# A change to a kernel

A Trainium2 kernel in Tile. Each change is traced through the code before it is run; then its result is given, and at the end why.

## The inputs

From the reference program:

~~~python
D_MODEL = 1024
BATCH = 1
SEQ = 1024
DEPTH = 1
DEC_BATCH = 8
DEC_SEQ = 8
PAST_LEN = 256
PAGE_SIZE = 128
D_RNN = D_MODEL
N_LRU_BLOCKS = 8
LRU_BLOCK = D_RNN // N_LRU_BLOCKS
LRU_CONV_W = 4
LRU_C = 8.0
N_HEADS = 8
HEAD_DIM = D_MODEL // (2 * N_HEADS)
V_DIM = 2 * HEAD_DIM
QK_WIDTH = N_HEADS * 2 * HEAD_DIM
V_WIDTH = N_HEADS * V_DIM
Q_BLOCK = 128
N_MEM = 256
MEM_HEADS = 4
MEM_HEAD_DIM = D_MODEL // MEM_HEADS
MEM_WIDTH = MEM_HEADS * MEM_HEAD_DIM
N_BRANCH = 3
D_FF = 3 * D_MODEL
FFN_CONV_W = 3
RMS_EPS = 1e-6
NEG_INF = -1e30
IN_SPLITS = (D_RNN, D_RNN, QK_WIDTH, QK_WIDTH, V_WIDTH, MEM_WIDTH, N_BRANCH * D_MODEL)
IN_WIDTH = sum(IN_SPLITS)
kernel_name = "hawk_diffattn_memxattn_convffn_step"
_first_inputs = setup_inputs
_narrow_inputs = setup_inputs
~~~

The reference program's inputs, by name, type and shape:

~~~text
x_prompt: float32 [1, 1024, 1024]
x_sample: float32 [8, 8, 1024]
mem_prompt: float32 [1, 256, 1024]
cache_k: float32 [1, 20, 128, 8, 2, 64]
cache_v: float32 [1, 20, 128, 8, 128]
page_table: int32 [8, 2]
cache_mem_k: float32 [1, 8, 256, 4, 256]
cache_mem_v: float32 [1, 8, 256, 4, 256]
state_lru_h: float32 [1, 8, 1024]
state_lru_conv: float32 [1, 8, 3, 1024]
state_ffn_conv: float32 [1, 8, 2, 6144]
g_pre_mix: float32 [1, 1024]
w_in: float32 [1, 1024, 9216]
w_lru_conv: float32 [1, 4, 1024]
b_lru_conv: float32 [1, 1024]
w_rg_a: float32 [1, 8, 128, 128]
b_rg_a: float32 [1, 1024]
w_rg_i: float32 [1, 8, 128, 128]
b_rg_i: float32 [1, 1024]
lru_lambda: float32 [1, 1024]
lambda_q1: float32 [1, 64]
lambda_k1: float32 [1, 64]
lambda_q2: float32 [1, 64]
lambda_k2: float32 [1, 64]
g_subln: float32 [1, 128]
g_mem: float32 [1, 1024]
w_mem_kv: float32 [1, 1024, 2048]
w_br_lru: float32 [1, 1024, 1024]
w_br_attn: float32 [1, 1024, 1024]
w_br_mem: float32 [1, 1024, 1024]
w_out: float32 [1, 1024, 1024]
g_post_mix: float32 [1, 1024]
g_pre_ffn: float32 [1, 1024]
w_up: float32 [1, 1024, 6144]
w_ffn_conv: float32 [1, 3, 6144]
b_ffn_conv: float32 [1, 6144]
w_down: float32 [1, 3072, 1024]
g_post_ffn: float32 [1, 1024]
~~~

## The kernel

This version passes the check below. Parts that the changes do not touch are left out, as marked.

~~~python
from collections import deque
from contextlib import ExitStack
import concourse.bass as bass
import concourse.tile as tile
from concourse import mybir
from concourse._compat import with_exitstack
F32 = mybir.dt.float32
F32R = mybir.dt.float32r
I32 = mybir.dt.int32
AF = mybir.ActivationFunctionType
ALU = mybir.AluOpType
AX = mybir.AxisListType.X
D = 1024
NC = 8
TP = 1024
TS = 64
T = TP + TS
NB = 8
NH = 8
NMH = 4
NFF = 24
GROUPS = ((0, 384), (384, 384), (768, 320))
EPS = 1e-6
NEG = -1e30
LAM_INIT = 0.8 - 0.6 * 1.0
SLOT = 1088
NSLOT = 42
NFG = 4
PRAW = 3
PSP = 2
PRT = 2
LX2 = 3
LX1 = 0
OS = (2, 3, 4, 4, 4)
TB = 10
RA = (1.7, 0.9)
RV = (1.7, 0.9)
RC = (1.6, 1.4)
RG = (1.0, 2.0)
RH = (1.5, 1.5)
SUM = 3
BC = 5
NY1 = 1
AVL = 6
LT = 3
YT = 8
WD = 4
XD = 5
RU = (1.5, 2.0)
NYF = 4
RP = 1.0
OPA = 2
NP1 = 2
LAG0 = 3
RB = (1.0, 1.0)
NY2 = 1
RO = 1.5
MD = 2
RD = 2.0
RF = 0.5
@with_exitstack
def layer_step(ctx: ExitStack, tc: tile.TileContext, a: dict, outs: list):
    nc = tc.nc
    pe, act, dve, pool, sp = nc.tensor, nc.scalar, nc.vector, nc.gpsimd, nc.sync
    cpool = ctx.enter_context(tc.tile_pool(name="const", bufs=1))
    spool = ctx.enter_context(tc.tile_pool(name="slots", bufs=NSLOT))
    mpool = ctx.enter_context(tc.tile_pool(name="small", bufs=1))
    ppool = ctx.enter_context(tc.tile_pool(name="psum", bufs=8, space=bass.MemoryType.PSUM))
    dpool = ctx.enter_context(tc.tile_pool(name="dram", bufs=1, space=bass.MemoryType.DRAM))
    uid = [0]
    def nm(p):
        uid[0] += 1
        return f"{p}{uid[0]}"
    def slot(shape=(128, T), dt=F32, name="s"):
        n = 1
        for d in shape[1:]:
            n *= d
        assert n <= SLOT
        return spool.tile(list(shape), dt, tag="s", name=nm(name))
    def bank(shape=(128, 512)):
        return ppool.tile(list(shape), F32, tag="b", bufs=8, name=nm("ps"))
    def tmp(n, dt=F32, bufs=TB):
        return mpool.tile([128, 384], dt, tag="t384", bufs=bufs, name=nm("t"))
    def tiny(n, bufs=24):
        return mpool.tile([128, 8], F32, tag="tiny", bufs=bufs, name=nm("y"))
    def const(shape, dt=F32, name="c"):
        return cpool.tile(list(shape), dt, name=nm(name))
    def f(x):
        return x.bitcast(F32)
# ... lines 90 to 92 left out
    def later(fn, delay=1):
        later_q.append([delay, fn])
    lanes = (deque(), deque())
    side = lanes[0]
    def tick():
        for e in list(later_q):
            e[0] -= 1
        while later_q and later_q[0][0] < 0:
            later_q.popleft()[1]()
    def advance(lane):
        for gen in list(lane):
            try:
                tail = next(gen)
            except StopIteration:
                lane.remove(gen)
                continue
            if not tail:
                break
    credit = [0.0, 0.0]
    def pump(*rates, tk=True):
        if tk:
            tick()
        for i, r in enumerate(rates):
            credit[i] += r
            while credit[i] >= 1.0:
                credit[i] -= 1.0
                advance(lanes[i])
    def drain(which=(0, 1)):
        while any(lanes[i] for i in which):
            tick()
            for i in which:
                advance(lanes[i])
    last_mm = [None]
    def load(dst, src):
        ins = sp.dma_start(dst, src)
        if last_mm[0] is not None:
            tc.add_manual_dep(ins.ins, last_mm[0].ins.name,
                              mybir.DependencyInfo(mybir.DependencyClass.NoSync, mybir.DependencyReason.SCHED_ONLY),
                              reason="queue order")
    def split(src, hi, lo, on_lo=None):
        act.copy(hi, src)
        (on_lo or dve).tensor_tensor(lo, src, f(hi), ALU.subtract)
    def mm3(ps, lh, ll, rh, rl, start, stop):
        pe.matmul(ps, lhsT=lh, rhs=rh, start=start, stop=False)
        pe.matmul(ps, lhsT=lh, rhs=rl, start=False, stop=False)
        last_mm[0] = pe.matmul(ps, lhsT=ll, rhs=rh, start=False, stop=stop)
# ... lines 139 to 150 left out
    def cols(w, c0, width=128, k0=0, kn=8):
        return (w[k0 * 128:(k0 + kn) * 128, c0:c0 + width].rearrange("(k p) m -> p k m", p=128),
                [128, kn, width])
    class Stream:
        def __init__(self):
            self.specs = []
            self.raw = {}
            self.hl = {}
            self.i = 0
        def load(self, i):
            if i < len(self.specs) and i not in self.raw and i not in self.hl:
                src, shape = self.specs[i][1]
                t = slot(shape, F32, "wr")
                load(t, src)
                self.raw[i] = t
        def split(self, i):
            if i < len(self.specs) and i not in self.hl:
                self.load(i)
                t = self.raw.pop(i)
                shape = self.specs[i][1][1]
                hi = slot(shape, F32R, "wh")
                lo = slot(shape, F32R, "wl")
                (dve.tensor_copy if i == 1 else act.copy)(hi, t)
                eng = dve if self.specs[i][0][0] in ("mkv", "o") and i % 2 else pool
                eng.tensor_tensor(lo, t, f(hi), ALU.subtract)
                self.hl[i] = (hi, lo)
        def get(self, key):
            i = self.i
            assert self.specs[i][0] == key, (self.specs[i][0], key)
            self.split(i)
            self.i += 1
            return self.hl.pop(i)
        def ahead(self, raw=2, sp_=1, end=None):
            n = raw + sp_ if end is None else max(0, min(raw + sp_, end - self.i))
            for j in range(min(sp_, n)):
                self.split(self.i + j)
            for j in range(sp_, n):
                self.load(self.i + j)
    W = Stream()
    w_in = a["w_in"][0]
# ... lines 191 to 193 left out
    OFF = dict(x=0, y=D, q=2 * D, k=3 * D, v=4 * D, c=5 * D, g=6 * D)
    def add(key, spec):
        W.specs.append((key, spec))
    for p in range(8):
        for kb in range(2):
            add(("mkv", p, kb), cols(w_mkv, p * 256, 256, kb * 4, 4))
    for c in range(NC):
        add(("y", c), cols(w_in, OFF["y"] + c * 128))
        add(("x", c), cols(w_in, OFF["x"] + c * 128))
    def add_br(b, wname, lag):
        for j in range(NC + lag):
            if j < NC:
                add(("g", b, j), cols(w_in, OFF["g"] + b * D + j * 128))
            if j >= lag:
                add(("b", b, j - lag), cols(a[wname][0], (j - lag) * 128))
    LAG = 2
    LRU_LAG = 3
    add_br(0, "w_br_lru", LAG0)
    for hp in range(4):
        for h in (2 * hp, 2 * hp + 1):
            add(("q", h), cols(w_in, OFF["q"] + h * 128))
            add(("k", h), cols(w_in, OFF["k"] + h * 128))
            if h % 2 == 0:
                for kb in range(2):
                    add(("v", hp, kb), cols(w_in, OFF["v"] + hp * 256, 256, kb * 4, 4))
    for c in range(NC):
        add(("c", c), cols(w_in, OFF["c"] + c * 128))
    add_br(1, "w_br_attn", NC)
    add_br(2, "w_br_mem", LAG)
    O_START = len(W.specs)
    for k in range(NC):
        add(("o", k), cols(a["w_out"][0], 0, D, k, 1))
    NG = NFF // NFG
# ... lines 227 to 232 left out
    PV = {}
    NPV = [0, 0]
    small = deque()
    def put_small(n):
        for _ in range(n):
            if small:
                sp.dma_start(*small.popleft())
    for i, keys in enumerate((("g_mem", "g_pre_mix"),
                              ("b_lru_conv", "w_lru_conv", "b_rg_a", "b_rg_i", "lru_lambda", "g_post_mix",
                               "g_pre_ffn", "g_post_ffn", "g_subln"))):
        for key in keys:
# ... lines 244 to 256 left out
    for i, key in enumerate(("lambda_q1", "lambda_k1", "lambda_q2", "lambda_k2")):
        small.append((lrow[:, i, :], a[key].to_broadcast([128, 64])))
    strow = slot([32, 1024], name="strow")
    small.append((strow[0:8, :], a["state_lru_h"].rearrange("o b d -> (o b) d")))
# ... lines 261 to 270 left out
    tiles = [(t, 128) for t in range(8)] + [(8, 64)]
    gtiles = (tiles[0:3], tiles[3:6], tiles[6:9])
    xin = {}
    def load_x(gi):
        for t, n in gtiles[gi]:
            x = slot([128, D], name="xt")
            src = a["x_prompt"][0, t * 128:(t + 1) * 128, :] if t < 8 else \
                a["x_sample"].rearrange("b t d -> (b t) d")
            sp.dma_start(x[:n], src)
            xin[t] = x
            put_small(2)
# ... lines 282 to 289 left out
    def tok_rstd(t, n, ss_col):
        junk = slot([128, D], name="junk")
        act.activation(out=junk[:n], in_=t[:n], func=AF.Square, accum_out=ss_col)
        v = tiny(1)
        pool.tensor_scalar(out=v[:n, 0:1], in0=ss_col, scalar1=1.0 / D, scalar2=EPS, op0=ALU.mult, op1=ALU.add)
        r = tiny(1)
        pool.tensor_tensor(r[:n, 0:1], v[:n, 0:1], mhalf[:n, 0:1], ALU.pow)
        return r
    def bcast_cols(parts):
        ps = bank()
        o = 0
        for ap, n in parts:
            pe.transpose(ps[:, o:o + n], in_=ap.to_broadcast([n, 128]), identity=ident[:n, :n])
            o += n
        return ps, o
    pv = [const([128, 16], name="pv0"), const([128, NPV[1]], name="pv1")]
    def put_params(i):
        ps = bank()
        n = NPV[i]
        pe.transpose(ps[:, 0:n], in_=rows[i][0:n, :], identity=ident[:n, :n])
        act.copy(pv[i], ps[:, 0:n])
    def P(key, c=0):
        i, o = PV[key]
        return pv[i][:, o + c:o + c + 1]
# ... lines 314 to 387 left out
        ps, _ = bcast_cols(rr)
# ... lines 389 to 402 left out
    def dense(wh, wl, ah, al, g, nk=8, rate=()):
        g0, gn = GROUPS[g]
        ps = bank()
        for k in range(nk):
            if k == nk // 2:
                pump(*[r / 2 for r in rate], tk=False)
            mm3(ps[:, 0:gn], wh(k), wl(k), ah[k][:, g0:g0 + gn], al[k][:, g0:g0 + gn], k == 0, k == nk - 1)
        return ps
    def unit(key, evac, ah=hh, al=hl, gs=(0, 1, 2), rate=(1.0,), raw=2, w=None):
        wh, wl = w or W.get(key)
        for n, g in enumerate(gs):
            ps = dense(lambda k: wh[:, k, :], lambda k: wl[:, k, :], ah, al, g, rate=rate)
            evac(g, ps)
            if n == 0:
                W.ahead(raw)
            pump(*[r / 2 for r in rate])
    def units(keys, evacs, ah, al, seq, rate=(1.0,), between=None):
        ws = [W.get(k) for k in keys]
        for n, gs in enumerate(seq):
            if n:
                between(n)
            for (wh, wl), evac in zip(ws, evacs):
                for g in gs:
                    ps = dense(lambda k: wh[:, k, :], lambda k: wl[:, k, :], ah, al, g)
                    evac(g, ps)
                    pump(*rate)
        W.ahead(1)
    mk_d = [dpool.tile([128, 2, 256], F32, name=f"mkd{h}") for h in range(NMH)]
    mv_d = [dpool.tile([128, 2, 256], F32, name=f"mvd{h}") for h in range(NMH)]
    def mem_tail(p, kv):
        ps = bank([128, 2, 256])
        for dc in range(2):
            for t in range(2):
                pe.transpose(ps[:, dc, t * 128:(t + 1) * 128], in_=kv[:, t, dc * 128:(dc + 1) * 128], identity=ident)
        kt = slot([128, 2, 256], name="mkt")
        act.copy(kt, ps)
        act.dma_start(mk_d[p], kt)
# ... lines 440 to 476 left out
    def finish():
        drain()
        for e in list(later_q):
            e[1]()
        later_q.clear()
# ... lines 482 to 489 left out
    XP = 3 + TP
# ... lines 491 to 494 left out
    def spad(hist):
        return mpool.tile([128, NB, 11], F32, tag="spad", bufs=6, name=nm("sp"))[:, :, 0:8 + hist]
    def evac_pad(pad, sv, hist, g, ps):
        g0, gn = GROUPS[g]
        n = min(gn, TP - g0)
        act.copy(pad[:, hist + g0:hist + g0 + n], ps[:, 0:n])
        if g == 2:
            act.copy(sv[:, :, hist:], ps[:, n:n + TS].rearrange("p (b t) -> p b t", b=NB))
    def s3(x):
        return x[:, TP:T].rearrange("p (b t) -> p b t", b=NB)
    def conv(pad, sv, hist, out, wcol, bcol, g0=0, g1=T):
        n = min(g1, TP)
        for j in range(hist + 1):
            for o, i in ((out[:, g0:n], pad[:, j + g0:j + n]), (s3(out), sv[:, :, j:j + 8]))[:2 if g1 == T else 1]:
                if j == 0:
                    dve.tensor_scalar(out=o, in0=i, scalar1=wcol(0), scalar2=bcol, op0=ALU.mult, op1=ALU.add)
                else:
                    dve.scalar_tensor_tensor(out=o, in0=i, scalar=wcol(j), in1=o, op0=ALU.mult, op1=ALU.add)
    def conv_steps(pad, sv, hist, out, wcol, bcol):
        for j in range(hist + 1):
            for o, i in ((out[:, 0:TP], pad[:, j:j + TP]), (s3(out), sv[:, :, j:j + 8])):
                if j == 0:
                    act.activation(out=o, in_=i, func=AF.Identity, scale=wcol(0), bias=bcol)
                else:
                    dve.scalar_tensor_tensor(out=o, in0=i, scalar=wcol(j), in1=o, op0=ALU.mult, op1=ALU.add)
            yield
# ... lines 521 to 530 left out
        for _ in range(LRU_LAG):
# ... lines 532 to 573 left out
        for half in range(2):
# ... lines 575 to 578 left out
        def put():
            sp.dma_start(o_lhp[0, 0:1, :], o[0:1, :])
            sp.dma_start(o_lhs[0], o[1:9, :])
            sp.dma_start(o_lcp[0, 0], o[9:12, :])
            sp.dma_start(o_lcs.rearrange("o b j d -> (o b j) d"), o[12:36, :])
# ... lines 584 to 587 left out
        def evac_y(g, ps, y=y):
            g0, gn = GROUPS[g]
            act.activation(out=y[:, g0:g0 + gn], in_=ps[:, 0:gn], func=AF.Gelu_apprx_tanh)
# ... lines 591 to 600 left out
    ms_d = [[dpool.tile([128, T], F32, name=f"msd{b}_{j}") for j in range(NC)] for b in range(2)]
    mh = [None] * NC
    ml = [None] * NC
    def branch(b, loader, rate, on_m, lag=LAG):
        sig = {}
        sig_d = [dpool.tile([128, T], F32, name=f"sgd{b}_{j}") for j in range(NC)] if lag > 4 else None
        bh = [None] * NC
        bl = [None] * NC
        for j in range(NC + lag):
            if j < NC:
                s = slot(name="sig")
                def evac_g(g, ps, s=s):
                    g0, gn = GROUPS[g]
                    act.activation(out=s[:, g0:g0 + gn], in_=ps[:, 0:gn], func=AF.Sigmoid)
                if j == 0:
                    side.append(loader(bh, bl))
                unit(("g", b, j), evac_g, rate=rate, raw=1 if j < lag or b else 2)
                if sig_d:
                    later(lambda j=j, s=s: sp.dma_start(sig_d[j], s))
                else:
                    sig[j] = s
            if j == lag - 1:
                drain()
            if j >= lag:
                jj = j - lag
                if sig_d:
                    s = slot(name="sig")
                    load(s, sig_d[jj])
                else:
                    s = sig.pop(jj)
                if b > 0:
                    mi = slot(name="mi")
                    load(mi, ms_d[b - 1][jj])
                def evac_b(g, ps, s=s):
                    g0, gn = GROUPS[g]
                    dve.tensor_tensor(s[:, g0:g0 + gn], s[:, g0:g0 + gn], ps[:, 0:gn], ALU.mult)
                    if b > 0:
                        dve.tensor_tensor(s[:, g0:g0 + gn], s[:, g0:g0 + gn], mi[:, g0:g0 + gn], ALU.add)
                unit(("b", b, jj), evac_b, ah=bh, al=bl, rate=rate, raw=1 if b else 2)
                on_m(jj, s)
    def spill_m(b):
        return lambda j, s: later(lambda: sp.dma_start(ms_d[b][j], s))
    def split_tile(src):
        hi = slot((128, T), F32R, "bh")
        lo = slot((128, T), F32R, "bl")
        split(src, hi, lo)
        return hi, lo
    def load_lru(bh, bl):
        for c in range(NC):
            while br[c] is None:
                yield True
            t = br[c]
            br[c] = None
            bh[c], bl[c] = split_tile(t)
            yield True
    branch(0, load_lru, RB, spill_m(0), LAG0)
    br_d = [[dpool.tile([128, T], F32, name=f"brd{b}_{h}") for h in range(NH)] for b in range(2)]
# ... lines 658 to 662 left out
    QK = {}
    VV = {}
    QKS = slot([128, 2, NH, TS], name="QKS")
    vs_d = [dpool.tile([TS, 256], F32, name=f"vsd{i}") for i in range(NH // 2)]
    def put_br(b, c, cs, src):
        def go():
            sp.dma_start(br_d[b][c][:, cs], src)
            done[b][c] += cs.stop - cs.start
        later(go)
    def load_br(b):
        def gen(bh, bl):
            raw = {}
            for c in range(NC + 1):
                if c < NC:
                    while done[b][c] < T:
                        yield True
                    raw[c] = slot(name="brl")
                    load(raw[c], br_d[b][c])
                    yield True
                if c:
                    bh[c - 1], bl[c - 1] = split_tile(raw.pop(c - 1))
                    yield True
        return gen
# ... lines 686 to 722 left out
    def subln_sums(sq, n):
        ps = bank()
        nt = (n + 127) // 128
        for i in range(nt):
            m = min(128, n - i * 128)
            pe.matmul(ps[0:m, i:i + 1], lhsT=sq[:, i * 128:i * 128 + m], rhs=ones[:, 0:1], start=True, stop=True)
        return ps
    def rstd_of(ps, n, count):
        nt = (n + 127) // 128
        v = tiny(nt)
        r = tiny(nt)
        full = n // 128
        pieces = ([(128, 0, full)] if full else []) + ([(n - full * 128, full, nt)] if nt > full else [])
        for m, i0, i1 in pieces:
            dve.tensor_scalar(out=v[0:m, i0:i1], in0=ps[0:m, i0:i1], scalar1=1.0 / count, scalar2=EPS,
                              op0=ALU.mult, op1=ALU.add)
            pool.tensor_tensor(r[0:m, i0:i1], v[0:m, i0:i1], mhalf[0:m, i0:i1], ALU.pow)
        return [(r[0:min(128, n - i * 128), i:i + 1], min(128, n - i * 128)) for i in range(nt)]
    def attn(h):
# ... lines 742 to 744 left out
        at = {}
        sums = {}
        for t in range(7 + AVL + BC):
# ... lines 748 to 791 left out
            if t < 8:
                qt = t
                L = 128 * (qt + 1)
# ... lines 795 to 859 left out
    def load_pages(h, bg, which):
        src = a["cache_k" if which == 0 else "cache_v"][0]
        t = slot([128, 4, 2, 128], name="pg")
        for b in range(4):
            for pg in range(2):
                i = 2 * (4 * bg + b) + pg
                if i not in regs:
                    regs[i] = sp.value_load(pt_sb[0:1, i:i + 1], min_val=0, max_val=src.shape[0] - 1)
                s_ = src[bass.DynSlice(regs[i], 1), :, h]
                load(t[:, b, pg, :], s_.rearrange("o t c d -> (o t) (c d)") if which == 0
                             else s_.rearrange("o t d -> (o t) d"))
        return t
    def sattn(h):
        sq = mpool.tile([128, NB, 32], F32, tag="sq", bufs=2, name=nm("sq"))
        vs = mpool.tile([TS, 128], F32, tag="vs", bufs=2, name=nm("vs"))
# ... lines 875 to 879 left out
        K, V, KT, PR, AT, OS = {}, {}, {}, {}, {}, {}
        ost = mpool.tile([128, TS], F32, tag="ost", bufs=2, name=nm("ost"))
        def trans(bg):
            k = K.pop(bg)
            kt = slot([128, 4, 256], name="kT")
            for i in range(2):
                ps = bank([128, 2, 256])
                for b in range(2):
                    for pg in range(2):
                        pe.transpose(ps[:, b, pg * 128:(pg + 1) * 128], in_=k[:, 2 * i + b, pg, :], identity=ident)
                (act.copy if i else dve.tensor_copy)(kt[:, 2 * i:2 * i + 2, :], ps)
            KT[bg] = kt
# ... lines 892 to 909 left out
        def weights(bg):
            pr, db = PR.pop(bg)
            ps = bank()
            for pg in range(2):
                pe.matmul(ps[:, pg * 128:(pg + 1) * 128], lhsT=pr[:, pg * 128:(pg + 1) * 128], rhs=db[:, 0:128],
                          start=True, stop=True)
            pe.matmul(ps[0:64, 256:384], lhsT=pr[:, 256:320], rhs=db[:, 0:128], start=True, stop=True)
            at = tmp(384)
            act.copy(at[:, 0:256], ps[:, 0:256])
            act.copy(at[0:64, 256:384], ps[0:64, 256:384])
            AT[bg] = at
# ... lines 921 to 937 left out
        def out(bg):
            ps = bank()
            pe.transpose(ps[:, 0:128], in_=OS.pop(bg)[:, 0:128], identity=ident)
            dve.tensor_scalar(out=ost[:, bg * 32:(bg + 1) * 32].rearrange("p (b q) -> p b q", b=4),
                              in0=ps[:, 0:128].rearrange("p (b x) -> p b x", b=4)[:, :, 0:8],
                              scalar1=gsub, scalar2=None, op0=ALU.mult)
# ... lines 944 to 971 left out
    for hp in range(4):
        for h in (2 * hp, 2 * hp + 1):
            qq = [slot([128, TP], F32R, "qq") for _ in range(2)]
            ql = [slot([128, TP], F32R, "ql") for _ in range(2)]
            HALF = (slice(0, 64), slice(64, 128))
            def evac_q(g, ps):
                g0, gn = GROUPS[g]
                n = min(gn, TP - g0)
                cs = slice(g0, g0 + n)
                for c in range(2):
                    own, other = HALF[c], HALF[1 - c]
                    act.copy(qq[c][own, cs], ps[own, 0:n])
                    dve.tensor_tensor(ql[c][own, cs], ps[own, 0:n], f(qq[c][own, cs]), ALU.subtract)
                    pool.tensor_copy(qq[c][other, cs], qq[c][own, cs])
                    pool.tensor_copy(ql[c][other, cs], ql[c][own, cs])
                if g == 2:
                    act.copy(QKS[:, 0, h, :], ps[:, n:n + TS])
            def k_out(h, g, kt):
# ... lines 990 to 999 left out
                def put():
                    sp.dma_start(kp_v[g0:g0 + nt * 128, h * 128:(h + 1) * 128].rearrange("(i p) m -> p i m", p=128),
                                 ko[:, 0:nt * 128].rearrange("p (i m) -> p i m", m=128))
                    if g == 2:
                        sp.dma_start(ks_v[:, h * 128:(h + 1) * 128], ko[0:TS, nt * 128:(nt + 1) * 128])
                later(put)
            def evac_k(g, ps):
                g0, gn = GROUPS[g]
                n = min(gn, TP - g0)
                kt = tmp(gn)
                act.copy(kt[:, 0:gn], ps[:, 0:gn])
                for c in range(2):
                    own, other = HALF[c], HALF[1 - c]
                    pool.tensor_copy(kk[c][own, g0:g0 + n], kt[own, 0:n])
                    dve.tensor_tensor(kk[c][other, g0:g0 + n], kt[own, 0:n], f(kk[c][own, g0:g0 + n]), ALU.subtract)
                if g == 2:
                    pool.tensor_copy(QKS[:, 1, h, :], kt[:, n:n + TS])
                later(lambda h=h: k_out(h, g, kt))
# ... lines 1018 to 1022 left out
            if h % 2 == 0:
                v_chunks(hp)
            lanes[1].append(sattn(h))
    MQ = {}
    MSQ = {}
# ... lines 1028 to 1031 left out
    def load_mkv(hm):
        t = slot([128, 2, 512], name="mraw")
        load(t[:, 0, :], mk_d[hm].rearrange("p a b -> p (a b)"))
        load(t[:, 1, :], mv_d[hm].rearrange("p a b -> p (a b)"))
        mraws[hm] = t
    def mem_attn(hm):
        q = [MQ.pop(2 * hm + i) for i in range(2)]
        mkh = slot([128, 2, 2, 256], F32R, "mkvh")
        mkl = slot([128, 2, 2, 256], F32R, "mkvl")
        split(mraws.pop(hm).rearrange("p x (a b) -> p x a b", a=2), mkh, mkl, pool)
        yield False
        yield False
# ... lines 1044 to 1046 left out
        for t in range(8):
            if 4 <= t:
# ... lines 1049 to 1058 left out
                if p % 2 == 1:
                    for vc in range(2):
                        put_br(1, 2 * hm + vc, slice((p - 1) * 256, (p + 1) * 256), om[:, vc, :])
            if 2 <= t < 6:
                p = t - 2
# ... lines 1064 to 1069 left out
                tl = slot([128, 2, 256], F32R, "ptl")
                split(ps, th, tl)
                pts[p] = (th, tl)
            if t < 4:
# ... lines 1074 to 1091 left out
    def smem(hm):
        q = MSQ[hm // 2][:, hm % 2]
        K, V, KT, PR, PT, OS = {}, {}, {}, {}, {}, {}
        ost = mpool.tile([128, 2, TS], F32, tag="ost2", bufs=2, name=nm("ost"))
        def load_m(bg, src):
            ts_ = [slot([128, 2, 2, 256], name="mpg") for _ in range(2)]
            for i in range(2):
                for b in range(2):
                    load(ts_[i][:, b], src[4 * bg + 2 * i + b, :, hm, :].rearrange("(g p) d -> p g d", p=128))
            return ts_
        def trans(bg):
            k = K.pop(bg)
            kt = [slot([128, 4, 256], name="mkT") for _ in range(2)]
            for i in range(2):
                for dc in range(2):
                    ps = bank([128, 2, 256])
                    for b in range(2):
                        for pg in range(2):
                            pe.transpose(ps[:, b, pg * 128:(pg + 1) * 128], in_=k[i][:, b, pg, dc * 128:(dc + 1) * 128],
                                         identity=ident)
                    (act.copy if dc else dve.tensor_copy)(kt[dc][:, 2 * i:2 * i + 2, :], ps)
            KT[bg] = kt
# ... lines 1114 to 1129 left out
        def weights(bg):
            pr = PR.pop(bg)
            ps = bank([128, 2, 128])
            for k in range(2):
                pe.transpose(ps[:, k, :], in_=pr[:, k * 128:(k + 1) * 128], identity=ident)
            pt = tmp(256)
            act.copy(pt[:, 0:256], ps.rearrange("p a b -> p (a b)"))
            PT[bg] = pt
        def values(bg):
            pt = PT.pop(bg)
            v = V.pop(bg)
            ps = bank()
            for pg in range(2):
                for b in range(4):
                    pe.matmul(ps[32 * b:32 * b + 32, 0:256], lhsT=pt[:, pg * 128 + 32 * b:pg * 128 + 32 * b + 32],
                              rhs=v[b // 2][:, b % 2, pg, :], start=(pg == 0), stop=(pg == 1))
            os_ = tmp(256)
            dve.tensor_copy(os_[:, 0:256], ps[:, 0:256])
            OS[bg] = os_
        def out(bg):
            ps = bank([128, 2, 128])
            os_ = OS.pop(bg)
            for vc in range(2):
                pe.transpose(ps[:, vc, :], in_=os_[:, vc * 128:(vc + 1) * 128], identity=ident)
            for vc in range(2):
                act.copy(ost[:, vc, bg * 32:(bg + 1) * 32].rearrange("p (b q) -> p b q", b=4),
                         ps[:, vc, :].rearrange("p (b x) -> p b x", b=4)[:, :, 0:8])
# ... lines 1157 to 1165 left out
        for vc in range(2):
            put_br(1, 2 * hm + vc, slice(TP, T), ost[:, vc, :])
    for c in range(NC):
        qh, ql = slot([128, TP], F32R, "cqh"), slot([128, TP], F32R, "cql")
        if c % 2 == 0:
            load_mkv(c // 2)
        def evac_c(g, ps):
            g0, gn = GROUPS[g]
            n = min(gn, TP - g0)
            split(ps[:, 0:n], qh[:, g0:g0 + n], ql[:, g0:g0 + n])
            if g == 2:
                act.copy(MSQ[c // 4][:, (c // 2) % 2, c % 2, :, 0:8], ps[:, n:n + TS].rearrange("p (b q) -> p b q", b=NB))
        unit(("c", c), evac_c, rate=RC, raw=1)
        MQ[c] = (qh, ql)
        if c % 2 == 1:
            side.append(mem_attn(c // 2))
            lanes[1].append(smem(c // 2))
    branch(1, load_br(0), RG, spill_m(1), NC)
    ms2 = dpool.tile([D, T], F32, name="ms2")
    ms2_v = ms2.rearrange("(k p) t -> p k t", p=128)
    G0, G1, G2 = (slice(g0, g0 + gn) for g0, gn in GROUPS)
    ORDER = (0, 3, 1, 4, 2, 5, 6, 7, 8)
    NTOK = [n for t, n in tiles]
    mt = {}
    def m_slots(t):
        mt[t] = (slot([128, NC, 128], F32R, "mh"), slot([128, NC, 128], F32R, "ml"))
    def m_load(t):
        n = NTOK[t]
        m_slots(t)
        load(f(mt[t][1])[:, :, 0:n], ms2_v[:, :, t * 128:t * 128 + n])
    def m_split(t):
        n = NTOK[t]
        hi, lo = mt[t]
        split(f(lo)[:, :, 0:n], hi[:, :, 0:n], lo[:, :, 0:n])
    def final_m(j, s):
        def store():
            sp.dma_start(ms2[j * 128:(j + 1) * 128, :], s)
        later(store) if j < NC - 1 else store()
        for t in ORDER[0:MD]:
            if j == 0:
                m_slots(t)
            hi, lo = mt[t]
            c = slice(t * 128, (t + 1) * 128)
            split(s[:, c], hi[:, j, :], lo[:, j, :])
        if j >= 4:
            for k in range(*((0, 1), (1, 2), (2, 3), (3, 4))[j - 4]):
                W.split(O_START + k)
        if j == 5:
            xrow(ORDER[0])
            sp.dma_start(gB, a["g_post_mix"].to_broadcast([128, D]))
    xrows = {}
    def xrow(t):
        n = NTOK[t]
        xrows[t] = slot([128, D], name="xr")
        load(xrows[t][0:n], a["x_prompt"][0, t * 128:t * 128 + n, :] if t < 8 else a["x_sample"].rearrange("b t d -> (b t) d"))
    gB = slot([128, D], name="gB")
    branch(2, load_br(1), RH, final_m)
    x2_d = dpool.tile([T, D], F32, name="x2d")
    ssq = {}
    def add_sq(key, src, gn):
        sq = tmp(gn)
        act.activation(out=sq[:, 0:gn], in_=src, func=AF.Square)
        if key not in ssq:
            ssq[key] = sq
        else:
            dve.tensor_tensor(ssq[key][:, 0:gn], ssq[key][:, 0:gn], sq[:, 0:gn], ALU.add)
    opt = {}
    h2x = [None] * NC
    h2 = []
    h2_n = [0]
    def opslot(name, p):
        if (name, p) not in opt:
            opt[name, p] = slot((128, T), F32R, "bop")
        return opt[name, p]
    def osplit(name, p, src, eng=None):
        x = opslot(name, p)
        split(src, x[:, G0], x[:, G1], eng)
    def tok_norm(ss, n):
        v = tiny(2)
        dve.tensor_tensor(v[0:n, 0:1], ss[0:n, 0:1], ss[0:n, 1:2], ALU.add)
        dve.tensor_scalar(out=v[0:n, 0:1], in0=v[0:n, 0:1], scalar1=1.0 / D, scalar2=EPS, op0=ALU.mult, op1=ALU.add)
        pool.tensor_tensor(v[0:n, 1:2], v[0:n, 0:1], mhalf[0:n, 0:1], ALU.pow)
        return v[0:n, 1:2]
    def post_mix(t, pss):
        n = NTOK[t]
        x = xrows.pop(t)
        y = slot([128, D], name="oy")
        half = [slice(512 * i, 512 * i + 512) for i in range(2)]
        ss = tiny(4)
        for i in range(2):
            act.activation(out=y[0:n, half[i]], in_=pss[i][0:n], func=AF.Square, accum_out=ss[0:n, i:i + 1])
        r = tok_norm(ss, n)
        yield False
        for i in range(2):
            dve.scalar_tensor_tensor(out=y[0:n, half[i]], in0=pss[i][0:n], scalar=r, in1=gB[0:n, half[i]],
                                     op0=ALU.mult, op1=ALU.mult)
        dve.tensor_tensor(x[0:n], x[0:n], y[0:n], ALU.add)
        ss2 = tiny(4)
        for i in range(2):
            act.activation(out=y[0:n, half[i]], in_=x[0:n, half[i]], func=AF.Square, accum_out=ss2[0:n, i:i + 1])
        r2 = tok_norm(ss2, n)
        yield False
        act.activation(out=y[0:n], in_=x[0:n], func=AF.Copy, scale=r2)
        load(x2_d[t * 128:t * 128 + n, :], x[0:n])
        yield False
        yield False
        for i in range(2):
            ps = bank([128, 4, 128])
            for q in range(4):
                pe.transpose(ps[:, q, 0:n], in_=y[0:n, i * 512 + q * 128:i * 512 + (q + 1) * 128], identity=ident[0:n, 0:n])
            for q in range(4):
                j = 4 * i + q
                o = h2[j][:, t * 128:t * 128 + n]
                if q % 2:
                    act.activation(out=o, in_=ps[:, q, 0:n], func=AF.Copy, scale=P("g_pre_ffn", j))
                else:
                    dve.tensor_scalar(out=o, in0=ps[:, q, 0:n], scalar1=P("g_pre_ffn", j), scalar2=None, op0=ALU.mult)
            yield False
        h2_n[0] += 1
    def put_ops():
        def b(kb, half, p):
            return h2[4 * kb + p][:, (G0, G1)[half]]
        while h2_n[0] < 6:
            yield True
        for kb in range(2):
            for p in range(4):
                osplit(("B11", "B21")[kb], p, b(kb, 0, p))
                yield False
        ts_ = []
        for p in range(4):
            dve.tensor_tensor(b(0, 0, p), b(0, 1, p), b(0, 0, p), ALU.subtract)
            t = tmp(384)[:, 0:384]
            dve.tensor_tensor(t, b(1, 1, p), b(0, 0, p), ALU.subtract)
            dve.tensor_tensor(b(0, 1, p), b(1, 1, p), b(0, 1, p), ALU.subtract)
            dve.tensor_tensor(b(1, 0, p), t, b(1, 0, p), ALU.subtract)
            ts_.append(t)
            yield False
        for p in range(4):
            osplit("T2", p, ts_[p])
        for name, kb, half in (("T3", 0, 1), ("T1", 0, 0), ("T4", 1, 0), ("B22", 1, 1)):
            yield False
            for p in range(4):
                osplit(name, p, b(kb, half, p))
        yield False
        while h2_n[0] < 9:
            yield True
        for j in range(NC):
            hi = opslot("B21" if j >= 4 else "B11", j % 4)[:, G2]
            lo = opslot("T2" if j >= 4 else "T1", j % 4)[:, G2]
            h2x[j] = (hi, lo)
            split(h2[j][:, G2], hi, lo)
            if j % 2:
                yield False
    def dense_x(wh, wl, xs, gn, nk, ps=None, first=True, last=True):
        ps = ps or bank()
        for k in range(nk):
            mm3(ps[:, 0:gn], wh(k), wl(k), *xs(k), first and k == 0, last and k == nk - 1)
        return ps
    sfc = a["state_ffn_conv"].rearrange("o b j d -> (o b j) d")
    fcs_v = o_fcs.rearrange("o b j d -> (o b j) d")
# ... lines 1326 to 1328 left out
    FS = {}
    FO = {}
    FW = NFG * 128
# ... lines 1332 to 1334 left out
    ff_d = [dpool.tile([128, T], F32, name=f"ffd{j}") for j in range(NFF)]
    def load_fs(j):
        t = tmp(256)
        sp.dma_start(t[0:16, 0:256].rearrange("p (s c) -> p s c", s=2), sfc_v[:, :, j * 128:(j + 1) * 128])
        def put():
            ps = bank()
            for s in range(2):
                pe.transpose(ps[:, s * 16:(s + 1) * 16], in_=t[0:16, s * 128:(s + 1) * 128], identity=ident[:16, :16])
            FS[j] = mpool.tile([128, 2, 16], F32, tag="fs", bufs=6, name=nm("fs"))
            act.copy(FS[j], ps[:, 0:32].rearrange("p (s r) -> p s r", s=2))
        return put
    def put_fo(j, fo):
        ft = tmp(256)
        ps = bank()
        for s in range(2):
            pe.transpose(ps[0:18, s * 128:(s + 1) * 128], in_=fo[:, s, :], identity=ident)
        act.copy(ft[0:18, 0:256], ps[0:18, 0:256])
        def put():
            x = ft[:, 0:256].rearrange("p (s c) -> p s c", s=2)
            sp.dma_start(fcp_v[:, :, j * 128:(j + 1) * 128], x[0:2])
            sp.dma_start(fco_v[:, :, j * 128:(j + 1) * 128], x[2:18])
        later(put)
    def ffn_tail(j, pads):
        fo = mpool.tile([128, 2, 18], F32, tag="fo", bufs=6, name=nm("fo"))
# ... lines 1359 to 1372 left out
        dve.tensor_tensor(v, c, v, ALU.mult)
        later(lambda: sp.dma_start(ff_d[j], v))
        yield False
        put_fo(j, fo)
        yield False
    def pads_of(j, s):
        pad = slot([128, 2 + TP], name="up")
        sv = spad(2)
        pool.memset(pad[:, 0:2], 0.0)
        pool.tensor_copy(sv[:, :, 0:2], FS[j][:, s, :].rearrange("p (b j) -> p b j", b=NB))
        return pad, sv
    xtl, ytl, sct, ptl = {}, {}, {}, {}
    def pieces(g):
        g0, gn = GROUPS[g]
        return [(i, min(128, gn - i * 128)) for i in range((gn + 127) // 128)]
    def put_tok(g, src, half, dst, eng):
        for i, n in pieces(g):
            ps = bank([128, 4, 128])
            for q in range(4):
                pe.transpose(ps[0:n, q, :], in_=src(4 * half + q)[:, i * 128:i * 128 + n], identity=ident)
            if dst is None:
                ptl[g, i] = ps
            else:
                eng(dst[g, i][0:n, half * 512:(half + 1) * 512], ps[0:n].rearrange("p a b -> p (a b)"))
    def tail_x(g):
        g0, gn = GROUPS[g]
        for i, n in pieces(g):
            xtl[g, i] = slot([128, D], name="xtl")
            load(xtl[g, i][0:n], x2_d[g0 + i * 128:g0 + i * 128 + n, :])
    def tail_evac(g, m, o):
        gn = GROUPS[g][1]
        sct[m] = tmp(gn)
        dve.tensor_scalar(out=sct[m][:, 0:gn], in0=o, scalar1=P("g_post_ffn", m), scalar2=None, op0=ALU.mult)
        if m == 5:
            for i, n in pieces(g):
                ytl[g, i] = slot([128, D], name="ytl")
            put_tok(g, lambda j: sct[j], 0, ytl, act.copy)
    def tail_out(g, src):
        g0, gn = GROUPS[g]
        if g != 2:
            for _ in range(NYF):
                yield False
        put_tok(g, lambda j: src[j], 1, None, None)
        rr = rstd_of(subln_sums(ssq.pop(("f", g)), gn), gn, D)
        for i, n in pieces(g):
            r = rr[i][0]
            y, x = ytl[g, i], xtl[g, i]
            for half in (1, 0):
                c = slice(half * 512, half * 512 + 512)
                yh = ptl[g, i][0:n].rearrange("p a b -> p (a b)") if half else y[0:n, c]
                dve.scalar_tensor_tensor(out=y[0:n, c], in0=yh, scalar=r, in1=x[0:n, c], op0=ALU.mult, op1=ALU.add)
            t0 = g0 + i * 128
            dst = o_yp[0, t0:t0 + n, :] if t0 < TP else o_ys.rearrange("b t d -> (b t) d")
            sp.dma_start(dst, y[0:n])
        yield False
    def ff_prep(fg):
        ks = range(fg * NFG, (fg + 1) * NFG)
        for k in ks:
            ffl[k] = slot((128, T), F32R, "ffl")
        cuts = [slice(g0, g0 + gn) for g0, gn in GROUPS] if fg == 0 else [slice(0, T)]
        for cut in cuts:
            for k in ks:
                load(f(ffl[k])[:, cut], ff_d[k][:, cut])
                if len(cuts) == 1:
                    yield False
# ... lines 1438 to 1440 left out
        for cut in cuts:
            for k in ks:
                split(f(ffl[k])[:, cut], ffh[k][:, cut], ffl[k][:, cut])
                yield False
    items = [(j, n) for j in range(NP1) for n in ("A11", "A12")] + \
# ... lines 1446 to 1450 left out
    def raw_w(i):
        if i >= len(items):
            return
        j, n = items[i]
        key = j, n[-1] == "g"
        if key not in raws:
            raws[key] = []
            for s in range(2):
                src, shape = cols(w_up, s * 3 * D + j * 128)
                t = slot(shape, F32, "wr")
                load(t, src)
                raws[key].append(t)
        return raws[key]
    def prep_op(i):
        if i >= len(items) or i in wops:
            return
        j, n = items[i]
        gt, vl = (t.rearrange("p k m -> p (k m)") for t in raw_w(i))
        if n == "S2":
            sums_[j] = slot([128, 2, 512], name="ws")
        s1, s2 = (sums_[j][:, x] for x in range(2)) if j in sums_ else (None, None)
        lo_, hi_ = slice(0, 512), slice(512, 1024)
        if n == "S2":
            dve.tensor_tensor(s1, vl[:, lo_], vl[:, hi_], ALU.add)
            dve.tensor_tensor(s2, s1, gt[:, lo_], ALU.subtract)
        elif n == "S3":
            dve.tensor_tensor(gt[:, lo_], gt[:, lo_], vl[:, lo_], ALU.subtract)
        elif n == "S4":
            dve.tensor_tensor(gt[:, hi_], gt[:, hi_], s2, ALU.subtract)
        src = dict(A11=gt[:, lo_], A12=gt[:, hi_], A21=vl[:, lo_], A22=vl[:, hi_], S1=s1, S2=s2,
                   S3=gt[:, lo_], S4=gt[:, hi_])[n[0:3]]
        w = slot([128, 2, 4, 128], F32R, "wop")
        split(src, w[:, 0].rearrange("p k m -> p (k m)"), w[:, 1].rearrange("p k m -> p (k m)"), pool)
        wops[i] = w
        if n in ("S4", "A22g"):
            del raws[j, n[-1] == "g"]
        if n == "S4":
            del sums_[j]
    wo = [W.get(("o", k)) for k in range(NC)]
    h2 += [slot(name="h2") for _ in range(NC)]
    xrow(ORDER[1])
    for i, t in enumerate(ORDER):
        n = NTOK[t]
        if i + 1 >= MD and i + 1 < 9 and ORDER[i + 1] not in mt:
            m_load(ORDER[i + 1])
        if i + 2 >= MD and i + 2 < 9:
            m_load(ORDER[i + 2])
        hi, lo = mt.pop(t)
        pss = [bank() for _ in range(2)]
        for k in range(NC):
            wh, wl = wo[k]
            for c in range(2):
                o, cs = pss[c][0:n], slice(512 * c, 512 * c + 512)
                pe.matmul(o, lhsT=hi[:, k, 0:n], rhs=wh[:, 0, cs], start=(k == 0), stop=False)
                pe.matmul(o, lhsT=hi[:, k, 0:n], rhs=wl[:, 0, cs], start=False, stop=False)
                last_mm[0] = pe.matmul(o, lhsT=lo[:, k, 0:n], rhs=wh[:, 0, cs], start=False, stop=(k == NC - 1))
            if k == 2 and i + 2 < 9:
                xrow(ORDER[i + 2])
            if k == 3 and i + 1 >= MD and i + 1 < 9:
                m_split(ORDER[i + 1])
            if i == 8 and k == 0:
                raw_w(0)
                fsput = {q: load_fs(q) for q in range(NP1)}
            if k % 2:
                pump(RO, RO)
        lanes[0].append(post_mix(t, pss))
        if i == 5:
            lanes[1].append(put_ops())
    del wo, hi, lo
    prep_op(0)
    prep_op(1)
    blk = {}
    def piece(w, rhs, gn, ps, first, last):
        return dense_x(lambda k: w[:, 0, k, :], lambda k: w[:, 1, k, :], rhs, gn, 4, ps, first, last)
    def op_rhs(name):
        def rhs(k):
            x = opt[name, k]
            return x[:, G0], x[:, G1]
        return rhs
    def g2_rhs(half):
        return lambda k: h2x[4 * half + k]
    for j in range(NP1):
        fsput.pop(j)()
    def gates2(s):
        s["pg"] = s.get("pg") or pads_of(s["j"], 0)
        return s["pg"]
    def vals2(s):
        s["pv"] = s.get("pv") or pads_of(s["j"], 1)
        return s["pv"]
    for i, (j, n) in enumerate(items):
        if n == "S2" and j == 0:
            while ("B22", 3) not in opt:
                pump(1.0, 1.0)
        if n == "A11g" and j == 0:
            drain()
        if n == "A11":
            blk[j] = dict(j=j)
        s = blk[j]
        with_g = j >= NP1
        prep_op(i)
        w = wops.pop(i)
        if n == "A11":
# ... lines 1553 to 1555 left out
        elif n == "A12":
            ps = piece(w, op_rhs("B21"), 384, None, True, True)
            dve.tensor_tensor(gates2(s)[0][:, 2:2 + 384], s["p1"], ps[:, 0:384], ALU.add)
        elif n == "S2":
# ... lines 1560 to 1581 left out
        prep_op(i + OPA)
        if n in ("A11", "A12", "A22") and with_g:
            pump(RP, RP)
        if n[-1] == "g" or with_g and n[0] == "A":
            half = int(n[2]) - 1
            if n[1] == "1":
                if half == 0:
                    s["g"] = piece(w, g2_rhs(0), 320, None, True, False)
                else:
                    piece(w, g2_rhs(1), 320, s["g"], False, True)
                    evac_pad(*gates2(s), 2, 2, s.pop("g"))
            else:
                if half == 0:
                    s["v"] = piece(w, g2_rhs(0), 320, None, True, False)
                else:
                    piece(w, g2_rhs(1), 320, s["v"], False, True)
                    evac_pad(*vals2(s), 2, 2, s.pop("v"))
        if n == "A22g" or n == "S4" and with_g:
            side.append(ffn_tail(j, (s["pg"], s["pv"])))
            del blk[j]
        if n in ("A12", "A11g"):
            raw_w(next((q for q in range(i, len(items)) if items[q][0] != j or (items[q][1][-1] == "g") != (n[-1] == "g")),
                       len(items)))
        if n == "S3" and NP1 <= j + 1 < NFF:
            fsput[j + 1] = load_fs(j + 1)
        if n == "S4" and j + 1 in fsput:
            fsput.pop(j + 1)()
        if n == "A22" and j == NFF - 1:
            lanes[1].append(ff_prep(0))
            W.ahead(1, 1)
        pump(RP, RP)
    drain((1,))
    for fg in range(NG):
        if fg + 1 < NG:
            lanes[1].append(ff_prep(fg + 1))
        fh = [ffh.pop(fg * NFG + k) for k in range(NFG)]
        fl = [ffl.pop(fg * NFG + k) for k in range(NFG)]
        last = fg == NG - 1
        if last:
            W.ahead(1, WD)
            tail_x(0)
            tail_x(1)
        if fg == 0:
            acc = [slot(name="acc") for _ in range(NC)]
        for p in range(3 if last else 1):
            for m2 in range(4):
                wh, wl = W.get(("d", fg, p, m2))
                for i in range(2):
                    m = 2 * m2 + i
                    for g in ((p,) if last else (0, 1, 2)):
                        g0, gn = GROUPS[g]
# ... lines 1633 to 1638 left out
                            dve.tensor_tensor(o, o, ps[:, 0:gn], ALU.add)
                        if last:
                            add_sq(("f", g), o, gn)
                            tail_evac(g, m, o)
                        if i == 0 and g == (p if last else 0):
                            W.ahead()
                        pump(RD, RF)
            if last:
                side.append(tail_out(p, dict(sct)))
                if p == 0:
                    tail_x(2)
        if not last:
            drain((1,))
    finish()
_OUTS = [((1, 1024, 1024), 'float32'), ((8, 8, 1024), 'float32'),
         ((1, 1, 1024, 8, 2, 64), 'float32'), ((1, 1, 1024, 8, 128), 'float32'),
         ((1, 1, 256, 4, 256), 'float32'), ((1, 1, 256, 4, 256), 'float32'),
         ((1, 1, 1024), 'float32'), ((1, 1, 3, 1024), 'float32'), ((1, 1, 2, 6144), 'float32'),
         ((1, 8, 8, 8, 2, 64), 'float32'), ((1, 8, 8, 8, 128), 'float32'),
         ((1, 8, 1024), 'float32'), ((1, 8, 3, 1024), 'float32'), ((1, 8, 2, 6144), 'float32')]
_INS = ['x_prompt', 'x_sample', 'mem_prompt', 'cache_k', 'cache_v', 'page_table', 'cache_mem_k', 'cache_mem_v',
        'state_lru_h', 'state_lru_conv', 'state_ffn_conv',
        'g_pre_mix', 'w_in', 'w_lru_conv', 'b_lru_conv', 'w_rg_a', 'b_rg_a', 'w_rg_i', 'b_rg_i', 'lru_lambda',
        'lambda_q1', 'lambda_k1', 'lambda_q2', 'lambda_k2', 'g_subln', 'g_mem', 'w_mem_kv',
        'w_br_lru', 'w_br_attn', 'w_br_mem', 'w_out', 'g_post_mix',
        'g_pre_ffn', 'w_up', 'w_ffn_conv', 'b_ffn_conv', 'w_down', 'g_post_ffn']
def kernel(**inputs):
# ... lines 1666 to 1672 left out
    for name in _INS:
        arr = _np.ascontiguousarray(inputs[name])
        arrays[f"in_{name}_dram"] = arr
        args[name] = nc.dram_tensor(f"in_{name}_dram", arr.shape, _mybir.dt.from_np(arr.dtype), kind="ExternalInput").ap()
    for i, (shape, dtype) in enumerate(_OUTS):
        dt = _mybir.dt.from_np(_np.dtype(dtype))
        outs.append(nc.dram_tensor(f"out_{i}_dram", shape, dt, kind="ExternalOutput").ap())
# ... lines 1680 to 1684 left out
~~~

## The check

Each version is built for the chip and then run in the instruction-level simulator with its race detector on. The run must end, and the outputs must be finite and agree with the reference within bounds. A version can fail by a data race, a semaphore race, a deadlock, NaN or inf, wrong values, a read of memory that it has not written, or a refusal by the build. The simulator fills memory that was never written with NaN and refuses most reads of bytes that still belong to an earlier tile. Tile gives a tile its slot at its first write; tiles of one tag take their slots in the order in which the code first writes them, while other ready work may be reordered; a deadlock over slots is found when the kernel is built.

## Change 1, to the kernel above

~~~diff
--- before.py
+++ after.py
@@ -56,6 +56,7 @@
 NY2 = 1
 RO = 1.5
 MD = 2
+YTR = 3
 RD = 2.0
 RF = 0.5
 @with_exitstack
@@ -1201,24 +1202,28 @@
         def store():
             sp.dma_start(ms2[j * 128:(j + 1) * 128, :], s)
         later(store) if j < NC - 1 else store()
-        for t in ORDER[0:MD]:
-            if j == 0:
-                m_slots(t)
-            hi, lo = mt[t]
-            c = slice(t * 128, (t + 1) * 128)
-            split(s[:, c], hi[:, j, :], lo[:, j, :])
-        if j >= 4:
-            for k in range(*((0, 1), (1, 2), (2, 3), (3, 4))[j - 4]):
+        if j >= 5:
+            for t in ORDER[0:MD]:
+                c = slice(t * 128, (t + 1) * 128)
+                if j == 5:
+                    m_slots(t)
+                    load(f(mt[t][1])[:, 0:5, :], ms2_v[:, 0:5, c])
+                hi, lo = mt[t]
+                if j == 7:
+                    split(f(lo)[:, 0:5, :], hi[:, 0:5, :], lo[:, 0:5, :])
+                split(s[:, c], hi[:, j, :], lo[:, j, :])
+            for k in (2 * (j - 5), 2 * (j - 5) + 1):
                 W.split(O_START + k)
         if j == 5:
+            gBx.append(slot([128, D], name="gB"))
+            sp.dma_start(gBx[0], a["g_post_mix"].to_broadcast([128, D]))
             xrow(ORDER[0])
-            sp.dma_start(gB, a["g_post_mix"].to_broadcast([128, D]))
     xrows = {}
     def xrow(t):
         n = NTOK[t]
         xrows[t] = slot([128, D], name="xr")
         load(xrows[t][0:n], a["x_prompt"][0, t * 128:t * 128 + n, :] if t < 8 else a["x_sample"].rearrange("b t d -> (b t) d"))
-    gB = slot([128, D], name="gB")
+    gBx = []
     branch(2, load_br(1), RH, final_m)
     x2_d = dpool.tile([T, D], F32, name="x2d")
     ssq = {}
@@ -1257,7 +1262,7 @@
         r = tok_norm(ss, n)
         yield False
         for i in range(2):
-            dve.scalar_tensor_tensor(out=y[0:n, half[i]], in0=pss[i][0:n], scalar=r, in1=gB[0:n, half[i]],
+            dve.scalar_tensor_tensor(out=y[0:n, half[i]], in0=pss[i][0:n], scalar=r, in1=gBx[0][0:n, half[i]],
                                      op0=ALU.mult, op1=ALU.mult)
         dve.tensor_tensor(x[0:n], x[0:n], y[0:n], ALU.add)
         ss2 = tiny(4)
@@ -1267,8 +1272,8 @@
         yield False
         act.activation(out=y[0:n], in_=x[0:n], func=AF.Copy, scale=r2)
         load(x2_d[t * 128:t * 128 + n, :], x[0:n])
-        yield False
-        yield False
+        for _ in range(YTR):
+            yield True
         for i in range(2):
             ps = bank([128, 4, 128])
             for q in range(4):
@@ -1510,13 +1515,14 @@
                 m_split(ORDER[i + 1])
             if i == 8 and k == 0:
                 raw_w(0)
+                lanes[1].append(put_ops())
                 fsput = {q: load_fs(q) for q in range(NP1)}
             if k % 2:
                 pump(RO, RO)
         lanes[0].append(post_mix(t, pss))
-        if i == 5:
-            lanes[1].append(put_ops())
     del wo, hi, lo
+    while ("B21", 3) not in opt:
+        pump(1.0 if h2_n[0] < 6 else 0.0, 1.0)
     prep_op(0)
     prep_op(1)
     blk = {}
@@ -1540,7 +1546,7 @@
     for i, (j, n) in enumerate(items):
         if n == "S2" and j == 0:
             while ("B22", 3) not in opt:
-                pump(1.0, 1.0)
+                pump(0.0, 1.0)
         if n == "A11g" and j == 0:
             drain()
         if n == "A11":
@@ -1620,7 +1626,6 @@
         if last:
             W.ahead(1, WD)
             tail_x(0)
-            tail_x(1)
         if fg == 0:
             acc = [slot(name="acc") for _ in range(NC)]
         for p in range(3 if last else 1):
@@ -1645,8 +1650,8 @@
                         pump(RD, RF)
             if last:
                 side.append(tail_out(p, dict(sct)))
-                if p == 0:
-                    tail_x(2)
+                if p < 2:
+                    tail_x(p + 1)
         if not last:
             drain((1,))
     finish()
~~~

### Trace

1. The diff, hunk by hunk.
 - `YTR = 3` is a new constant.
 - `final_m`: the first two `mt` pairs (tag "s") are created at j == 5 instead of j == 0. `lo[:, 0:5]` is loaded from `ms2`, hi/lo 0:5 are split at j == 7, and six "o" weights are split early instead of four.
 - `gB` becomes `gBx[0]`, created at j == 5.
 - `post_mix` reads `gBx[0]`, and two `yield False` become three `yield True`.
 - `put_ops` is appended at i == 8, k == 0 instead of after i == 5. A loop before `prep_op(0)` pumps until `("B21", 3)` exists.
 - The wait for `("B22", 3)` pumps `(0.0, 1.0)` instead of `(1.0, 1.0)`.
 - `tail_x(1)` and `tail_x(2)` are issued one p later each.

2. Is `ms2_v[:, 0:5, c]` written before it is read? Stores 0 to 4 go through `later` with delay 1, so each is emitted on its second tick. Between `on_m(4)` and `on_m(5)` lie the units ("g",2,7) and ("b",2,5), three ticking pumps each. Store 4 is therefore emitted before the load, and Tile tracks `ms2`, a pool tile. Blocks 5, 6 and 7 come from `split(s[:, c], ...)` at those j. Shapes are [128, 5, 128] on both sides, with t = 0 and 3 (n = 128). All eight blocks are filled; closed.

3. Is the j == 7 split legal? It copies `f(lo)` to hi on ScalarE, then subtracts in place into lo on VectorE, the form of `m_split`. All of it is SBUF and dependency-tracked.

4. `gBx`: `branch(2, ...)` appends it at j == 5, before any `post_mix` runs. The DMA fills all 128 partitions. Each `W.split(O_START + k)` for k = 0..5 loads its own raw, and `get` later pops the same keys. Slots after `on_m(6)`: bh/bl 16, b7 weights 2, sig about 3, mt 4, o 8, gB and xr 2, about 35 of 42. Closed.

5. `tail_x(p + 1)` runs after block p has been issued, and `tail_out(p + 1)` is appended only after the next block, so `xtl[1]` and `xtl[2]` exist by then. Closed.

6. Lane 0 by hand. `advance` stops at a False and continues past a True. `pump(RO, RO)` gives 6 advances per i. One `post_mix` now takes steps 1F, 2F, 3T, 4T, 5T, 6F, 7F, then stop; steps 6 and 7 hold the transposes. Generator 0 takes steps 1 to 6 in i = 1. From i = 4 the pattern is steady: the older generator takes 5, 6, 7, stop while the newer takes 1, then 2, 3, 4. At the end of i = 8 generator 7 has done step 4, and `h2_n` is 7. Generator 8 is appended afterwards.

7. Lane 1. `put_ops` gets 6 advances in i = 8: B11 0..3, B21 0 and 1. The new loop pumps lane 0 at 0.0, because `h2_n` is already 7, and lane 1 twice, so B21 3 exists and the loop ends. Items 0..3 are (0,A11), (0,A12), (1,A11), (1,A12), with one `pump(RP, RP)` each. Lane 1 does the four combination steps. Lane 0: generator 7 step 5 and generator 8 step 1; 7 step 6; 7 step 7; 7 stops and generator 8 takes step 2.

8. What follows at (0, S2)? Part of the item list is left out; S2 is taken as item 4, the earliest place it can have. The B22 loop pumps lane 1 five times: T2, T3, T1, T4, B22. Lane 0 does not move, so generator 8 stays at step 2, with its transposes ahead. They come four and five item pumps later (steps 3, 4, 5, 6, 7 at items 4 to 8).

9. Does tag "s" hold through B22?
 - `opt` has 7 names × 4 = 28 slots, all needed later.
 - h2 has 8. B22 reads h2[4..7], and each h2 is read again by the G2 split, which waits for `h2_n` of 9.
 - Raws for j = 0 and 1 take 4, held to A22 or S4.
 - The "up" pads written by the A12 items take 2.
 - "ws" takes 1 and prepared "wop" tiles 2.
 - Generator 8's y takes 1 and its x takes 1.

 That is 47 against 42.

10. The passing code must be reconciled, since it also reaches about 46 in code order (its x is already stored). There generator 8 has done four steps by the end of item 3. The `pump(1.0, 1.0)` in the B22 loop emits its first transposes, and the pump of item 4 the second. Those banks follow only the piece of item 4, whose weight is already prepared. `h2_n` becomes 9 at item 5, and the G2 splits of h2[0..3] write into the already allocated B11 and T1 tiles, taking no new slot. Being ready work, they can run while B22 waits for a slot. That frees y and h2[0..3], five slots: 41, under 42.

11. Is the same release possible after the change? x can go: the scale and the store of step 3 need no slot. The two prepared wops can go if the pieces of items 4 and 5 run. The transposes need tag "b" banks. In code order these come after the pieces of items 4 to 7, and banks of one tag are first written in that order. The piece of item 6 needs the weight of `prep_op(6)`, called in item 4 after the B22 loop, so its "s" slot comes after B22 in tag order. Hence B22 waits for a slot, item 6's wop waits behind B22, item 6's bank waits for the wop, generator 8's transposes wait behind that bank, and the G2 splits and y wait for the transposes.

12. Is there still room without that release? opt 28, h2 8, raws 4, up 2, ws 1 and y 1 make 44 with both wops and x already gone. Even without ws it is 43, above 42. No printed line frees another: raws go at A22 or S4, pads at `ffn_tail`, h2 at the G2 splits. The left-out item list could move S2 or its companions, so the arithmetic carries that uncertainty.

13. Other candidates. `put_ops` combinations touch only G0 and G1 of h2, written by the first six tiles, and generators finish in order, so no stale read or wrong value appears. The later `drain()` at A11g precedes any use of `h2x`. No new operand is in PSUM or on GPSIMD.

14. Weighing: the data flow is sound throughout. The one fault is the stalled lane 0 at the B22 wait, which moves the last `post_mix` transposes behind weights that need slots B22 is itself waiting for. The forecast is a slot deadlock found at build, with reserve for the unseen item order.

Verdict before the run: it deadlocks (chance of passing: 36 in 100).

### Result

The version deadlocked.

~~~text
DeadlockException: Deadlock detected!
Tile bop2955_18808 (needed by I-18809, InstTensorCopy from kernel.py::134) is waiting for a slot of tag 's' of pool 'slots' (bufs=42); all of that tag's slots are held by bop2891_18506, bop2894_18539, bop2895_18542, bop2898_18567, bop2899_18584, bop2900_18587, bop2901_18590, bop2902_18593, bop2937_18754, bop2938_18757, bop2939_18760, bop2940_18763, bop2941_18766, bop2942_18769, bop2943_18772, bop2944_18775, bop2945_18778, bop2946_18781, bop2947_18784, bop2948_18787, bop2949_18790, bop2950_18793, bop2951_18796, bop2952_18799, bop2953_18802, bop2954_18805, h22789_17769, h22790_17770, h22791_1777 [cut]
If the tiles on a line above must be live at the same time, raise bufs= for their tag or give some of them another tag.
  line 1685, in kernel: with _tile.TileContext(nc, schedule_with_timeline_sim=True) as tc:
~~~

## Trying a fix

Steps 8, 9, 11 and 12 hold. The message prints 26 held `bop` slots, so `bop2955_18808` is the 27th of 28, the third B22 tile; from h2 on it is cut. `pump(0.0, 1.0)` is the fault: the repair must place the last transposes' banks before item 6's.

~~~diff
--- before.py
+++ after.py
@@ -1547,5 +1547,5 @@
         if n == "S2" and j == 0:
             while ("B22", 3) not in opt:
-                pump(0.0, 1.0)
+                pump(1.0, 1.0)
         if n == "A11g" and j == 0:
             drain()
~~~

Five pumps carry generator 8 through steps 3 to 7, so its transposes come before item 4's piece. The G2 splits of h2[0..3] then need no new slot. With x and y gone the demand is 45; four h2 releases give 41, under 42, before any prepared wop leaves. The margin is thin and part of the item list is unseen. A later fault in the tail remains possible, though its x tiles now overlap less. Chance of passing: 80 in 100.

The patched version passed the check.

The run confirms that moving lane 0 again in the B22 wait lets the build finish and the check pass; the patched version was not run on a chip. The patch cures the fault. It gives up the frozen lane 0 in that wait, and the rest of the change stays. "must place" is too strong, since shorter `h2` lives would also free slots. The forecast's 45 and 41 take item places from left-out lines. The message is cut inside its third `h2` name, so the holders after the first `h2` names are counted, not printed.

## Why change 1 failed

Tiles of one tag are first written in code order, so where a tag "s" allocation can be served only by a release that needs a bank, that bank's user must be emitted before any bank user that needs a tag "s" slot allocated after the waiting one. The rule is the build's slot assignment. Before the change, generator 8 had done four steps by the end of item 3, and `pump(1.0, 1.0)` in the B22 wait moved lane 0 together with `put_ops`, so the last transposes were emitted early enough. With the longer `post_mix` of the change it enters that wait with two steps done, and the frozen lane keeps it there.

On a chip. The build stops while the instructions are being ordered, so no program exists and nothing reaches a chip.

On a chip. The build stops while the instructions are being ordered, so no program exists and nothing reaches a chip.

The trace in hindsight. The forecast deadlock is the one reported: a B22 tile waits for a slot of tag "s". The chain through the banks in step 11 is traced from the code and is not in the message. Steps 6 to 8 decided it and hold when recounted. Step 12's total of 44 puts the first refused request at the 27th operand tile, as reported. In step 10 only the second of the two banks follows the piece of item 4; the first comes in the B22 loop, before it. The "one fault" of step 14 is too narrow, since the extra yield in `post_mix` and the later start of `put_ops` set how far generator 8 has come and how long the wait is. Steps 8 to 12 took S2 as item 4 and the item order from left-out lines. The stop at B22 agrees with that, and so does the pass of the patched version, which changed only that wait; neither shows the left-out order itself.

To carry over. When a change stops or delays one generator lane against another, check whether that lane holds work that must run before the slots which the other lane's allocations need can be released, and count the tag at each allocation. Follow the bank and weight order that would have to run first to free them.
